# A change to a kernel

A Trainium2 kernel in raw Bass. Each change is traced through the code before it is run; then its result is given, and at the end why.

## The inputs

From the reference program:

~~~python
D_MODEL = 1024
BATCH = 1
SEQ = 1024
DEPTH = 1
DEC_BATCH = 8
DEC_SEQ = 4
PAST_LEN = 8192
PAGE_SIZE = 128
D_CONV = D_MODEL // 2
D_POOL = D_MODEL - D_CONV
D_MIX = D_CONV + D_POOL
CONV_WIDTH = 31
CONV_CTX = CONV_WIDTH - 1
CONV_HEADS = 8
POOL_WINDOWS = (2, 4, 8, 16)
N_POOL_GROUPS = len(POOL_WINDOWS)
POOL_GROUP = D_POOL // N_POOL_GROUPS
POOL_CTX = max(POOL_WINDOWS) - 1
N_MEM = 256
X_HEADS = 4
X_HEAD_DIM = D_MODEL // X_HEADS
D_FF = 4 * D_MODEL
LN_EPS = 1e-5
DN_ALPHA = (2.0 * DEPTH) ** 0.25
DN_BETA = (8.0 * DEPTH) ** -0.25
kernel_name = "hybrid_conv_pool_xattn_decoder_step"
_drawn_inputs = setup_inputs
def setup_inputs(seed: int = 0) -> dict:
    key = jax.random.key(seed)
    ks = iter(jax.random.split(key, 40))
    nrm = lambda shape, scale: jax.random.normal(next(ks), shape, jnp.float32) * scale
    d_in = 2 * D_CONV + D_POOL
    return {
        "x_prompt": nrm((BATCH, SEQ, D_MODEL), 1.0),
        "x_sample": nrm((DEC_BATCH, DEC_SEQ, D_MODEL), 1.0),
        "mem_prompt": nrm((BATCH, N_MEM, D_MODEL), 1.0),
        "cache_mem_k": nrm((DEPTH, DEC_BATCH, N_MEM, X_HEADS, X_HEAD_DIM), 1.0),
        "cache_mem_v": nrm((DEPTH, DEC_BATCH, N_MEM, X_HEADS, X_HEAD_DIM), DN_BETA),
        "state_conv": nrm((DEPTH, DEC_BATCH, CONV_CTX, D_CONV), 0.5),
        "state_pool": nrm((DEPTH, DEC_BATCH, POOL_CTX, D_POOL), 1.0),
        "w_in": nrm((DEPTH, D_MODEL, d_in), D_MODEL ** -0.5),
        "b_in": nrm((DEPTH, d_in), 0.02),
        "conv_w": nrm((DEPTH, CONV_WIDTH, D_CONV), CONV_WIDTH ** -0.5),
        "conv_b": nrm((DEPTH, D_CONV), 0.02),
        "gn_g": 1.0 + nrm((DEPTH, D_CONV), 0.02),
        "gn_b": nrm((DEPTH, D_CONV), 0.02),
        "pool_w": nrm((DEPTH, N_POOL_GROUPS, POOL_GROUP, POOL_GROUP), POOL_GROUP ** -0.5),
        "pool_scale": 1.0 + nrm((DEPTH, D_POOL), 0.1),
        "w_out": nrm((DEPTH, D_MIX, D_MODEL), D_MIX ** -0.5 * DN_BETA),
        "ln1_g": 1.0 + nrm((DEPTH, D_MODEL), 0.02),
        "ln1_b": nrm((DEPTH, D_MODEL), 0.02),
        "xq_w": nrm((DEPTH, D_MODEL, D_MODEL), D_MODEL ** -0.5),
        "xk_w": nrm((DEPTH, D_MODEL, D_MODEL), D_MODEL ** -0.5),
        "xv_w": nrm((DEPTH, D_MODEL, D_MODEL), D_MODEL ** -0.5 * DN_BETA),
        "xo_w": nrm((DEPTH, D_MODEL, D_MODEL), D_MODEL ** -0.5 * DN_BETA),
        "ln2_g": 1.0 + nrm((DEPTH, D_MODEL), 0.02),
        "ln2_b": nrm((DEPTH, D_MODEL), 0.02),
        "w1": nrm((DEPTH, D_MODEL, D_FF), D_MODEL ** -0.5),
        "b1": nrm((DEPTH, D_FF), 0.02),
        "w2": nrm((DEPTH, D_FF, D_MODEL), D_FF ** -0.5 * DN_BETA),
        "b2": nrm((DEPTH, D_MODEL), 0.02),
        "ln3_g": 1.0 + nrm((DEPTH, D_MODEL), 0.02),
        "ln3_b": nrm((DEPTH, D_MODEL), 0.02),
    }
def setup_inputs(seed=0):
    import zlib
    import numpy as np
    out = dict(_drawn_inputs(seed))
    spreads = {}
    factors = {'b_in': 2.689,
     'conv_b': 6.293,
     'gn_g': 21.4,
     'gn_b': 22.128,
     'ln1_g': 2.729,
     'ln1_b': 2.741,
     'ln2_g': 2.706,
     'ln2_b': 2.747,
     'b1': 4.62,
     'b2': 18.826,
     'ln3_g': 7.581,
     'ln3_b': 8.015,
     'pool_scale': 3.84}
    for name, (base, spread) in spreads.items():
        noise = np.random.default_rng([zlib.crc32(name.encode()), seed]).standard_normal(out[name].shape)
        drawn = base * np.exp(spread * noise) if base else spread * noise
        out[name] = __import__('jax').numpy.asarray(drawn.astype(out[name].dtype))
    for name, factor in factors.items():
        out[name] = (out[name] * factor).astype(out[name].dtype)
    return out
~~~

## The kernel

This version passes the check below. Parts that the changes do not touch are left out, as marked.

~~~python
from contextlib import ExitStack
import concourse.bass as bass
from concourse import mybir
P = 128
D = 1024
NB = D // P
TP = 1024
SB, ST = 8, 4
TS = SB * ST
T = TP + TS
D_CONV = 512
CB = D_CONV // P
# ... lines 13 to 16 left out
PCTX = 15
NMEM = 256
HEADS = 4
FF = 4096
FFG = 4
GB = FF // P // FFG
ALPHA = 2.0 ** 0.25
SCALE = 256.0 ** -0.5
EPS = 1e-5
CHUNKS = ((0, 384), (384, 768), (768, 1056))
TILES = tuple(128 * t for t in range(8)) + (T - P,)
NT = len(TILES)
PIECES = [(slice(k, k + 2), *CHUNKS[0]) for k in range(0, NB, 2)]
PIECES += [(slice(k, k + 4), *c) for c in CHUNKS[1:] for k in range(0, NB, 4)]
SLAB = NB * P
EXT = TP + CTX
DEXT = ST + CTX
PEXT = TP + PCTX
DPEXT = ST + PCTX
# ... lines 36 to 43 left out
for _name, _n in (("conv_w", CB * TAPS), ("b_in", 12), ("conv_b", 4), ("gn_g", 4), ("gn_b", 4), ("pool_scale", 4),
                  ("ln1_g", 8), ("ln1_b", 8), ("ln2_g", 8), ("ln2_b", 8), ("ln3_g", 8), ("ln3_b", 8),
                  ("b1", 32), ("b2", 8), ("ramp", 4 * 16), ("eps", 1), ("half", 62)):
# ... lines 47 to 51 left out
SIX = {b: 1 for b in range(6)}
LN_MEAN = {6: 2, 7: 1}
ROWS = (NB, NB, NB - 1)
SUMMED = (0, 7, 14, 20)
E2_LAST = (("E2L", 2), ("E2L", 5), ("E2M", 0), ("E2M", 3), ("E2L", 2), ("E2L", 5), ("E2N", 7), ("E2M", 3))
def times(n, banks):
    return {b: n * k for b, k in banks.items()}
LINEAR = (times(4, SIX), (2, 5))
SCORE, TURNED, VALUES, DSCORE, DTURNED, DPICK = (6, 7, 0), (1, 4), (2, 5), 3, 5, 2
BY_CHUNK = {2: 0}
UP = FF // P
S_ST = S_FF + UP
# ... lines 64 to 66 left out
VU = (UP - NB) // 2
# ... lines 68 to 74 left out
HT = T // 2
FORMS = ("11", "s2", "s1", "s3", "s4", "12", "22")
FORM_HIGHS = (0, 2, 5, 6, 3, 1, 4)
KEPT = UP - NB
# ... lines 79 to 87 left out
def mapped(banks):
    return {ATT_BANKS[b]: n for b, n in banks.items()}
ONE_BANK = ({0: 4, 3: 4}, (0, 3))
HALVES = (times(4, {0: 1, 1: 1, 3: 1, 4: 1}), ())
MEAN_AT = ((6, 7, 4, 5), (3, 6, 7, 4), (4, 5, 6, 7))
RSTD_AT = ((4, 5, 6, 7), (4, 5, 6, 7), (1, 2, 6, 7))
ONE_EACH = [{b: 1 for b in at} for at in (*MEAN_AT, *RSTD_AT)]
E1_STAGE = ("E1", "E1B", "E1C", "E1D")
STAGES = [("IN", times(6, SIX), (2, 5)), ("K", *ONE_BANK), ("V", {0: 1, 1: 1, 3: 1, 4: 1}, (3, 4)),
          ("PM", {b: 3 for b in POOL_BANKS}, ()), ("E1", SIX, (5,)), ("GM", {6: 1}, ()),
          ("M0", ONE_EACH[0], ()), ("M1", ONE_EACH[1], ()), ("M2", ONE_EACH[2], ()), ("E1B", SIX, (5,)), ("GV", {6: 1}, ()),
          ("R0", ONE_EACH[3], ()), ("E1C", SIX, (5,)), ("R1", ONE_EACH[4], ()), ("E1D", SIX, (5,)), ("R2", ONE_EACH[5], ()),
          ("E2", *HALVES), ("E2L", {2: 2, 5: 2}, (5,)), ("C1", LN_MEAN, ()), ("T1", SIX, ()),
          ("E2M", {0: 1, 3: 2}, (3,)), ("E2N", {7: 1}, ()),
          ("XQ", *LINEAR), ("ATT", {6: 6, 7: 5, 0: 5, 1: 8, 4: 8, 2: 8, 5: 8}, ()), ("DS", {DSCORE: 1}, (DSCORE,)),
          ("C2", {6: 1, 7: 1}, ()), ("DEC", {DTURNED: 1, DPICK: 1, 6: 2, 7: 2}, tuple(range(8))),
# ... lines 104 to 110 stand in the diff
    FREED[_name], FILLED[_name] = dict(_n), dict(_f)
    for _b, _k in _uses.items():
        _n[_b] += _k
        _f[_b] += 0 if _b in _silent else _k
def decoder_step(nc, hidden, xT, memT, slabs, pool_w, params, consts, conv_state, pool_state, dec_kv,
                 yT, kT, v_out, conv_p, conv_s, pool_p, pool_s):
    f32, f32r = mybir.dt.float32, mybir.dt.float32r
    ALU = mybir.AluOpType
    ACT = mybir.ActivationFunctionType
    AX = mybir.AxisListType.X
    ctx = ExitStack()
    BASE = 16512
    O_XH = BASE
# ... lines 124 to 126 left out
    O_KV = O_W + 6 * SLAB * 4
# ... lines 128 to 156 left out
    dkv = at("dec_kv", [P, 3, ST, 512], f32, O_XH)
# ... lines 158 to 164 left out
    gsel = at("gn_select", [P, 6, P // 2], f32, O_S + 2048)
    parts = [s[:, k, 0:TP] for k in range(2)] + [at("tap_part", [P, TP], f32, O_KV + 2 * T * 4)[:]]
    sums = at("window_sums", [P, 2, T], f32, O_KV)
    acc = at("ffn_sum", [P, NB, T], f32, O_KV)
    relu = at("relu", [P, 2, T], f32, O_KV + NB * T * 4)
    s3 = at("ln3_scratch", [P, 4, T], f32, O_XH)
# ... lines 171 to 199 left out
    inv128, inv_d, ident = con[:, 0:P], con[:, P:2 * P], con[:, 2 * P:3 * P]
    def col(name, i=0, n=1):
        c = COLS[name] + i
        return par[:, c:c + n] if isinstance(c, int) else par[:, bass.ds(c, n)]
    banks = ctx.enter_context(nc.psum_tensor("bank", [P, 8, 512], f32))
    ps = [banks[:, b, :] for b in range(8)]
    conv_sum = banks[:, 6:8, :].rearrange("p b n -> p (b n)")
    sems = {}
    def sem(name):
        if name not in sems:
            sems[name] = ctx.enter_context(nc.semaphore(name))
        return sems[name]
    full = [sem(f"bank_full{b}") for b in range(8)]
    free = [sem(f"bank_free{b}") for b in range(8)]
    split_done, used = sem("split_done"), sem("slab_used")
    class Own:
        def __init__(self, eng, name):
            self.eng, self.sem, self.n = eng, sem(name), 0
        def done(self, ins):
            ins.then_inc(self.sem, 1)
            self.n += 1
            return self.n
        def wait(self, n=None):
            self.eng.wait_ge(self.sem, self.n if n is None else n)
        def link(self, ins):
            self.done(ins)
            self.wait()
# ... lines 227 to 235 left out
    def over_blocks(ap, n=NB):
        return ap.unsqueeze(1).broadcast_to([P, n, ap.shape[-1]])
    def slab_arrived(eng, stage, n, p, c, i, last=2):
# ... lines 239 to 241 left out
        else:
            eng.wait_ge(full[b], FILLED[stage][b] + i + 1)
# ... lines 244 to 286 left out
    def _(sp):
# ... lines 288 to 345 left out
        sp.wait_ge(full[VALUES[1]], FILLED["ATT"][VALUES[1]] + 8)
# ... lines 347 to 351 left out
        def hidden_out(j):
# ... lines 353 to 355 left out
            sp.dma_start(hidden[:, UP + j, :], block_high(j).bitcast(f32)).then_inc(sem(f"hidden_out{p}"), 16)
# ... lines 357 to 434 left out
    def _(pool):
        high_done = sem("high_done")
        own = Own(pool, "pool_own")
# ... lines 438 to 440 left out
        def split(n, p, turn, own=0, slots=(wh, wl), freed=None, at=None):
# ... lines 442 to 483 left out
        def gated(i):
# ... lines 485 to 489 left out
            pool.tensor_tensor(qf[:, i, CTX + a:EXT], s[:, 3, a:TP], s[:, 2, a:TP], ALU.mult).then_inc(sem("u_done"), 1)
            pool.tensor_tensor(conv_dec(i)[:, :, CTX:DEXT], by_request(s[:, 3, TP:T]), by_request(s[:, 2, TP:T]),
                               ALU.mult).then_inc(sem("u_done"), 1)
# ... lines 493 to 498 left out
        def widen(g, w):
# ... lines 500 to 505 left out
            if w == 1:
                pool.sem_inc(sem("tokens_read"), 1)
        def sample_products(i):
# ... lines 509 to 519 left out
            own.wait()
            pool.sem_inc(sem("sample_products"), 1)
        def window_mean(g):
# ... lines 523 to 534 left out
            pool.sem_inc(sem("delta_done"), 1)
# ... lines 536 to 538 left out
        def tap_add(products, out, part):
            pool.wait_ge(sem("tap_product_k_full"), products)
            own.done(pool.tensor_tensor(parts[out], parts[out], parts[part], ALU.add))
            own.wait()
            pool.sem_inc(sem("tap_added"), 1)
# ... lines 544 to 550 left out
        for g, wn in enumerate(WINDOWS):
            pool.tensor_scalar(col("pool_scale", g), col("pool_scale", g), 1.0 / wn, None, ALU.mult).then_inc(sem("scale_set"), 1)
# ... lines 553 to 609 left out
        pool.tensor_scalar(minus128[:], inv128, -1.0, None, ALU.mult).then_inc(sem("minus_set"), 1)
        def out_split_low(n):
            slot = n % 2
            pool.wait_ge(sem("out_w_high"), n - S_E2)
            pool.sem_inc(high_done, 1)
# ... lines 615 to 621 left out
        def squares_added(c, lo, hi):
            a, z = CHUNKS[c]
            for j in range(lo, hi):
                pool.wait_ge(sem("row_squared"), NB * c + j + 1)
                if j > 1:
                    pool.wait_ge(sem("row_added"), SUMMED[c] + j - 1)
                pool.tensor_tensor(s[:, 1, a:z], s[:, 1, a:z], squares[:, j % 4, a:z], ALU.add).then_inc(sem("row_added"), 1)
# ... lines 629 to 644 left out
        pool.sem_inc(high_done, 1)
# ... lines 646 to 649 left out
        pool.sem_inc(high_done, 1)
# ... lines 651 to 655 left out
        for c, (a, z) in enumerate(CHUNKS):
            if c < 2:
                pool.wait_ge(full[3 + c], FILLED["XQ"][3 + c] + 4)
            else:
                pool.wait_ge(used, S_XQ + 8)
            for b in range(2):
                ins = pool.tensor_tensor(xf[:, b, a:z], xh[:, b, a:z].bitcast(f32), xl[:, b, a:z].bitcast(f32), ALU.add)
                ins.then_inc(sem("x_restored") if c == 2 else sem("x_piece_restored"), 1)
# ... lines 664 to 669 left out
        for h in range(HEADS):
            part = [q[:, 2 * h:2 * h + 2, j, TP:T].bitcast(f32).rearrange("p f (n t) -> p f n t", n=SB) for j in range(2)]
            pool.tensor_tensor(qz[:, 2 * h:2 * h + 2, :, h * ST:(h + 1) * ST], part[0], part[1], ALU.add)\
# ... lines 673 to 676 left out
        for b in VALUES:
            pool.wait_ge(full[b], FILLED["ATT"][b] + 8)
# ... lines 679 to 697 left out
        def ff_low(j):
            pool.wait_ge(sem("out_w_high"), N_BY_ACT + j + 1)
            pool.sem_inc(high_done, 1)
# ... lines 701 to 710 left out
        pool.sem_inc(high_done, 2)
# ... lines 712 to 745 left out
                    form_low(G, 4 + i // 3)
        for j in range(2):
            pool.wait_ge(sem("late_w_high"), j + 1)
            pool.tensor_tensor(wl[:, j, :], raw[:, j, :], wh[:, j, :].bitcast(f32), ALU.subtract).then_inc(split_done, 1)
        for j in range(2, NB):
            pool.wait_ge(sem("late_w_high"), j + 1)
            pool.tensor_tensor(late_low[:, j - 2, :], raw[:, j % 2, :], late_high[:, j - 2, :].bitcast(f32), ALU.subtract)\
                .then_inc(split_done, 1)
        for c, (a, z) in enumerate(CHUNKS):
            for j in range(1, ROWS[c]):
                pool.wait_ge(sem("row_squared"), 24 + (NB * c + j + 1))
                if j > 1:
                    pool.wait_ge(sem("row_added"), 20 + (SUMMED[c] + j - 1))
# ... lines 759 to 764 stand in the diff
        for i, j in enumerate(BY_POOL):
            pool.wait_ge(sem("tail_centred"), i + 1)
            pool.tensor_tensor(acc[:, j, a:z], acc[:, j, a:z], s3[:, 0, a:z], ALU.mult).then_inc(sem("tail_scaled"), 1)
    @block.tensor
    def _(pe):
        def take(b, n):
            if not (isinstance(n, int) and n == 0):
                pe.wait_ge(free[b], n)
        def product(out, w_high, w_low, x_high, x_low, first, last):
            pe.matmul(out, w_high, x_high, start=first, stop=False)
            pe.matmul(out, w_high, x_low, start=False, stop=False)
            return pe.matmul(out, w_low, x_high, start=False, stop=last)
        def slab_chunk(stage, p, c, i, parts, a, z, ready, signal, slots=(wh, wl), slot=None):
            b = 3 * p + c
            slot = p if slot is None else slot
            take(b, FREED[stage][b] + i)
            for k in range(NB):
                if ready:
                    ready(c, k)
                w = slice(k * P, (k + 1) * P)
# ... lines 785 to 820 left out
        with pe.Fori(0, 4) as i:
            for p in range(2):
                pe.wait_ge(sem("split_half"), 2 * i + p + 1)
                take(3 * p, FREED["K"][3 * p] + i)
                for k in range(NB):
                    if k == 4:
                        pe.wait_ge(split_done, S_K + 2 * i + p + 1)
                    w = slice(k * P, (k + 1) * P)
                    last = product(ps[3 * p][:, 0:NMEM], wh[:, p, w], wl[:, p, w], mem[:, 0, k], mem[:, 1, k], k == 0, k == 7)
                last.then_inc(used, 1)
        def pool_map(g):
# ... lines 832 to 834 left out
            for c, (a, z) in enumerate(CHUNKS):
                turn, b = divmod(3 * g + c, 4)
                b = POOL_BANKS[b]
                take(b, FREED["PM"][b] + turn)
# ... lines 839 to 844 left out
        for i in range(2):
            for n in range(4):
                p = n % 2
                pe.wait_ge(sem("split_half"), S_V - S_K + 4 * i + n + 1)
                for mt in range(2):
                    b = 3 * mt + i
                    if n == 0:
                        take(b, FREED["V"][b])
                    if mt == 1 and i == 1:
                        pool_map(n)
                    m = slice(mt * P, (mt + 1) * P)
                    for k in range(2):
                        if mt == 0 and k == 1:
                            pe.wait_ge(split_done, S_V + 4 * i + n + 1)
                        w = slice(k * 512, (k + 1) * 512)
# ... lines 860 to 898 left out
        def gn_spread(stage, c, at_banks, row):
# ... lines 900 to 902 left out
            for i, b in enumerate(at_banks):
                rows = slice(32 * i, 32 * i + 32)
                pe.matmul(ps[b][:, 0:z - a], gsel[rows, 2 * c:2 * c + 2, :], s[rows, row, 0:z - a], start=True, stop=True,
                          tile_position=(32 * i, 0)).then_inc(full[b], 1)
# ... lines 907 to 914 left out
        pe.wait_ge(sem("gn_select"), CB)
# ... lines 916 to 935 left out
        def ln_stats(n, c):
# ... lines 937 to 942 left out
            elif n == 1:
                pe.wait_ge(sem("row_summed"), SUMMED[c + 1])
                pe.wait_ge(sem("row_joined"), NB * (c + 1))
# ... lines 946 to 956 left out
            elif n == 1:
                pe.wait_ge(sem("row_squared"), NB * (c + 1))
                pe.wait_ge(sem("row_added"), SUMMED[c + 1])
# ... lines 960 to 1179 left out
        for j, c in W1_ORDER:
# ... lines 1181 to 1183 left out
            slab_chunk("W1", p, c, j // 2, x_parts, *CHUNKS[c], x_normed(2) if j == 0 else None, used if c == 2 else full[3 * p + c],
# ... lines 1185 to 1187 left out
        def up_product(f):
# ... lines 1189 to 1193 left out
            if f < 4:
                for n in (2 * k, 2 * k + 1):
                    take(n, FREED["UP"][n])
# ... lines 1197 to 1203 left out
            for c in range(2):
                t = slice(c * HT // 2, (c + 1) * HT // 2)
                for kb in range(4):
                    w = slice(kb * P, (kb + 1) * P)
# ... lines 1208 to 1213 left out
        pairs("W1B", S_FF + 4, 0, 2, x_parts)
        def unit_product(U, i):
# ... lines 1216 to 1220 left out
            if f < 4:
                for n in (2 * k, 2 * k + 1):
                    take(n, FREED["ST"][n])
            else:
                pe.wait_ge(sem("st_added"), f - 3)
            for c in range(2):
                out = ps[2 * k + c][:, 0:HT // 2]
                t = slice(c * HT // 2, (c + 1) * HT // 2)
                for kb in range(2):
                    w = slice(kb * P, (kb + 1) * P)
# ... lines 1231 to 1239 left out
        def down_chunk(j, c):
# ... lines 1241 to 1247 left out
            take(b, FREED["W2"][b] + j // 2)
            for k in range(NB):
                if j == 0:
                    hidden_ready(c, k)
                w = slice(k * P, (k + 1) * P)
                last = product(ps[b][:, 0:z - a], high[:, slot, w], low[:, slot, w], *q_parts(k, a, z), k == 0, k == NB - 1)
            last.then_inc(used if c == 2 else full[b], 1)
        def pivot_3(c):
# ... lines 1256 to 1258 left out
            if c:
                pe.wait_ge(sem("row_summed"), 20 + (SUMMED[c]))
            take(b, FREED["C3"][b] + c // 2)
            pe.matmul(ps[b][:, 0:z - a], inv128, acc[:, 0, a:z], start=True, stop=True).then_inc(full[b], 1)
        def stats_3(c):
            a, z = CHUNKS[c]
            mean, var = ps[c][:, 0:z - a], ps[3 + c][:, 0:z - a]
            take(c, FREED["T3"][c])
            whole = c < 2
            pe.wait_ge(sem("row_summed"), 20 + (SUMMED[c + 1]))
            means = pe.matmul(mean, inv_d, s3[:, 0, a:z], start=True, stop=whole)
            pe.wait_ge(sem("row_added"), 20 + (SUMMED[c + 1]))
            take(3 + c, FREED["T3"][3 + c])
            variances = pe.matmul(var, inv_d, s3[:, 1, a:z], start=True, stop=whole)
            pe.wait_ge(sem("row_joined"), 24 + (NB * (c + 1)))
            if not whole:
                means = pe.matmul(mean, inv_d, acc[:, NB - 1, a:z], start=False, stop=True)
            means.then_inc(full[c], 1)
            pe.wait_ge(sem("row_squared"), 24 + (NB * (c + 1)))
# ... lines 1278 to 1283 stand in the diff
                if j == 1:
# ... lines 1285 to 1291 stand in the diff
        def first_high(p):
            act.wait_ge(sem(f"raw_in{p}"), 16)
            act.copy(wh[:, p, :], raw[:, p, :]).then_inc(sem("in_w_high"), 1)
        first_high(0)
        for i, (f, a, z) in enumerate(PIECES):
            if i == 4:
                first_high(1)
            act.wait_ge(sem(f"x_in{i}"), 16)
            act.copy(xh[:, f, a:z], xf[:, f, a:z]).then_inc(sem("x_high"), 1)
        act.wait_ge(sem("mem_in"), 16)
        act.copy(mem[:, 0], memf[:, 1]).then_inc(sem("mem_high"), 1)
        act.wait_ge(sem("const_in"), 32)
        def in_high(n):
            p = n % 2
            act.wait_ge(sem(f"raw_in{p}"), 16 * (n // 2 + 1))
            act.wait_ge(used, n - 1)
            act.copy(wh[:, p, :], raw[:, p, :]).then_inc(sem("in_w_high"), 1)
        def gate_part(i, n, j, func, bias):
            p = n % 2
            for c, (a, z) in enumerate(CHUNKS):
                b = slab_arrived(act, "IN", n, p, c, n // 2)
                act.activation(s[:, j, a:z], ps[b][:, 0:z - a], func, bias=col("b_in", bias)).then_inc(free[b], 1)
# ... lines 1314 to 1319 left out
        def conv_outputs(i):
# ... lines 1321 to 1323 left out
            act.dma_start(conv_s[:, i], conv_dec(i)[:, :, ST:DEXT]).then_inc(sem(f"conv_out{i}"), 16)
        def pool_inputs(g):
            n = POOLED[g]
            p, turn = n % 2, n // 2
            for c, (a, z) in enumerate(CHUNKS):
                b = slab_arrived(act, "IN", n, p, c, turn)
                zp = min(z, TP)
                ins = act.activation(qf[:, CB + g, PCTX + a:PCTX + zp], ps[b][:, 0:zp - a], ACT.Identity,
                                     bias=col("b_in", 2 * CB + g))
                if z > TP:
                    own.done(ins)
                    ins = act.activation(pool_dec(g)[:, :, PCTX:DPEXT], by_request(ps[b][:, zp - a:z - a]),
                                         ACT.Identity, bias=col("b_in", 2 * CB + g))
                ins.then_inc(free[b], 1)
                if z > TP:
                    own.wait()
                    act.wait_ge(free[b], FREED["IN"][b] + turn + 1)
        def pool_outputs(g):
# ... lines 1342 to 1347 left out
            act.dma_start(pool_s[:, g], pool_dec(g)[:, :, ST:DPEXT]).then_inc(sem(f"pool_out{g}"), 16)
# ... lines 1349 to 1352 left out
        def slab_high(n):
# ... lines 1354 to 1357 left out
            for a in range(2):
                act.copy(halves(wh, p)[:, a], raw_slots[k][:, a]).then_inc(sem("mem_w_high"), 1)
        def tap_product(i, n, part):
            act.activation(parts[part], qf[:, i, APART[i][n]:APART[i][n] + TP], ACT.Copy,
                           scale=col("conv_w", TAPS * i + APART[i][n])).then_inc(sem("tap_product_k_full"), 1)
# ... lines 1363 to 1407 left out
        for j in range(NB):
            slab_high(S_K + 2 + j)
            b = slab_arrived(act, "K", S_K + j, j % 2, 0, j // 2, last=0)
            act.copy(kf[:, j, :], ps[b][:, 0:NMEM]).then_inc(sem("tap_product_k_full"), 1)
            act.copy(kh[:, j, :], ps[b][:, 0:NMEM]).then_inc(free[b], 1)
# ... lines 1413 to 1416 left out
        def pool_high(g):
            turn, b = divmod(3 * g + 2, 4)
            b = POOL_BANKS[b]
            act.wait_ge(full[b], FILLED["PM"][b] + turn + 1)
            for c, (a, z) in enumerate(CHUNKS):
                turn, b = divmod(3 * g + c, 4)
                b = POOL_BANKS[b]
                act.wait_ge(full[b], FILLED["PM"][b] + turn + 1)
                act.activation(q[:, CB + g, 0, a:z], ps[b][:, 0:z - a], ACT.Copy, scale=col("pool_scale", g))\
                    .then_inc(sem("mix_high"), 1)
        def v_part(i):
            act.wait_ge(used, S_V + 4 * (i + 1))
            act.wait_ge(full[i], FILLED["V"][i] + 1)
            w = slice(i * 512, (i + 1) * 512)
            for mt in range(2):
                b = 3 * mt + i
                ins = act.copy(vf[:, mt, w], ps[b][:])
                if i == 0:
                    ins.then_inc(free[b], 1)
                else:
                    ins.then_inc(sem("v_full"), 1)
                    act.copy(vh[:, mt, w], ps[b][:]).then_inc(free[b], 1)
# ... lines 1439 to 1449 left out
        for mt in range(2):
            act.copy(vh[:, mt, 0:512], vf[:, mt, 0:512]).then_inc(sem("v_full"), 1)
        act.wait_ge(sem("v_full"), 4)
        act.dma_start(v_out, vf[:]).then_inc(sem("v_out"), 16)
        for i in range(CB):
            rows = slice(32 * i, 32 * i + 32)
            act.copy(gsel[rows], ident[rows, 32 * i:32 * i + 6].unsqueeze(2).broadcast_to([32, 6, P // 2])).then_inc(sem("gn_select"), 1)
        row = slice(0, CHUNKS[0][1])
        act.wait_ge(full[6], FILLED["GM"][6] + 1)
        act.copy(s[:, 1, row], ps[6][:, row]).then_inc(free[6], 1)
        act.wait_ge(free[6], FREED["GM"][6] + 1)
        act.sem_inc(sem("gn_mean"), 1)
        for c, (a, z) in enumerate(CHUNKS):
            for i, b in enumerate(MEAN_AT[c]):
                act.wait_ge(free[b], FREED[f"M{c}"][b] + 1)
                act.activation(qf[:, i, T + a:T + z], qf[:, i, a:z], ACT.Square).then_inc(sem("gn_sq"), 1)
        act.wait_ge(full[6], FILLED["GV"][6] + 1)
        act.activation(s[:, 0, row], ps[6][:, row], ACT.Sqrt, bias=col("eps")).then_inc(free[6], 1)
        def gn_outputs(c):
            a, z = CHUNKS[c]
            for i in range(CB + 1):
# ... lines 1471 to 1475 left out
                if i:
                    act.wait_ge(sem("gn_out"), CB * c + i)
                    act.copy(q[:, i - 1, 0, a:z], qf[:, i - 1, T + a:T + z]).then_inc(sem("mix_high"), 1)
        def out_high_half(n):
# ... lines 1480 to 1487 left out
            act.copy(high, raw[:, slot, :]).then_inc(sem("out_w_high"), 1)
# ... lines 1489 to 1493 left out
        def ln_1():
            def first(c):
# ... lines 1496 to 1499 left out
                act.copy(first_round[:, a:z], xf[:, 0, a:z]).then_inc(sem("first_round"), 1)
            def square(c, lo, hi):
                a, z = CHUNKS[c]
                for j in range(lo, hi):
                    act.wait_ge(sem("row_joined"), NB * c + j + 1)
                    if j > 4:
                        act.wait_ge(sem("row_added"), SUMMED[c] + j - 4)
                    act.activation(squares[:, j % 4, a:z] if j else s[:, 1, a:z], xf[:, j, a:z], ACT.Square)\
                        .then_inc(sem("row_squared"), 1)
            mean_square, std, affine = ln_parts(1, s)
# ... lines 1510 to 1535 left out
        def ln_parts(n, scr, x=xf):
            def mean_square(c):
                a, z = CHUNKS[c]
                act.wait_ge(full[c], FILLED[f"T{n}"][c] + 1)
                act.activation(scr[:, 0, a:z], ps[c][:, 0:z - a], ACT.Square).then_inc(sem("ln_mean_sq"), 1)
            def std(c):
                a, z = CHUNKS[c]
                act.wait_ge(sem("ln_var"), 3 * (n - 1) + c + 1)
                y = ps[3 + c][:, 0:z - a]
                act.activation(y, y, ACT.Sqrt, bias=col("eps")).then_inc(sem("ln_std"), 1)
            def affine(c, half):
                a, z = CHUNKS[c]
                for j in range(4 * half, 4 * half + 5):
                    if j < 4 * half + 4:
                        if j % 2 == 0:
                            act.wait_ge(sem("ln_scaled"), 4 * c + 12 * (n - 1) + j // 2 + 1)
                        act.activation(x[:, j, a:z], x[:, j, a:z], ACT.Identity, scale=col(f"ln{n}_g", j),
                                       bias=col(f"ln{n}_b", j)).then_inc(sem("x_norm"), 1)
                    if j > 4 * half and n < 3:
                        act.wait_ge(sem("x_norm"), NB * (3 * (n - 1) + c) + j)
                        act.copy(xh[:, j - 1, a:z], xf[:, j - 1, a:z]).then_inc(sem("x_norm_high"), 1)
# ... lines 1557 to 1566 left out
        def ln_chunks(n, scr):
            mean_square, std, affine = ln_parts(n, scr)
# ... lines 1569 to 1574 left out
            def late_square(k):
# ... lines 1576 to 1581 left out
                act.activation(out, xf[:, SECOND[k], a:z], ACT.Square).then_inc(sem("ln_sq_late"), 1)
            def ff_high(j):
# ... lines 1584 to 1586 left out
                act.copy(keep_high[:, 2 + j, :] if j < 2 else wh[:, p, :], raw[:, p, :]).then_inc(sem("out_w_high"), 1)
# ... lines 1588 to 1639 left out
        def prob_t_high(i, hh):
            for t in range(2):
                b = TURNED[t]
                act.wait_ge(full[b], FILLED["ATT"][b] + 2 * i + hh + 1)
                if i:
                    act.wait_ge(full[VALUES[1]], FILLED["ATT"][VALUES[1]] + 2 * i + hh - 1)
                act.copy(pth[:, hh, :, t * P:(t + 1) * P], ps[b][:].rearrange("p (j n) -> p j n", j=4))\
                    .then_inc(sem("prob_t_high"), 1)
        def o_high(i, hh):
            for j in range(2):
                b = VALUES[j]
                act.wait_ge(full[b], FILLED["ATT"][b] + 2 * i + hh + 1)
# ... lines 1652 to 1672 left out
        for g in range(2):
            y = ps[DSCORE][:, g * NMEM:(g + 1) * NMEM]
            act.activation(y, y, ACT.Exp, bias=small[:, 48 + g:49 + g], accum_out=small[:, 50 + g:51 + g]).then_inc(sem("dec_exp"), 1)
        def dec_prob_t():
            act.wait_ge(sem("dec_pt_full"), 1)
            act.copy(dpt[:].rearrange("p m n -> p (m n)"), ps[DTURNED][:]).then_inc(free[DTURNED], 1)
        def dec_out(g, half):
# ... lines 1680 to 1682 left out
            act.copy(dout[:, half * 512:(half + 1) * 512], ps[6 + half][:]).then_inc(free[6 + half], 1)
        def pivot_kept(stage, c, b):
            a, z = CHUNKS[c]
            act.wait_ge(full[b], FILLED[stage][b] + 1)
            act.copy(s[:, 2, a:z], ps[b][:, 0:z - a]).then_inc(free[b], 1)
        def square_12(j):
# ... lines 1689 to 1692 left out
            act.activation(s[:, 3 if j else 1, 0:z], xf[:, j, 0:z], ACT.Square).then_inc(sem("ln_sq"), 1)
# ... lines 1694 to 1706 left out
        act.copy(q[:, :, 0, TP:T], ps[DPICK][:, 0:NMEM].rearrange("p (f n) -> p f n", n=TS)).then_inc(sem("o_high"), 1)
# ... lines 1708 to 1710 left out
        def form_high(G, *which):
            for i in which:
# ... lines 1713 to 1716 left out
                act.copy(forms_high[G % 2][:, i], forms_full[G % 2][:, i]).then_inc(sem("form_high"), 1)
        def w_form_high(U, i):
# ... lines 1719 to 1727 left out
            act.copy(wh_forms[:, f % 8, :], weight_source(U, i)).then_inc(sem("w_form_high"), 1)
        def up_high_out(j, squares_before):
            act.wait_ge(sem("square"), squares_before)
            act.copy(block_high(j), relu[:, j % 2, :]).then_inc(sem("unit_high"), 1)
# ... lines 1732 to 1735 left out
        def sum_begin(*blocks):
            for j in blocks:
                act.activation(acc[:, j, :], xh[:, j, :].bitcast(f32), ACT.Identity, scale=ALPHA, bias=col("b2", j)).then_inc(sem("sum_begun"), 1)
        def x_high(k):
            act.wait_ge(sem("form_sums"), k + 1)
            act.copy(xs_high[:, k], xs_full[:, k]).then_inc(sem("form_high"), 1)
        def up_high(f):
# ... lines 1743 to 1752 left out
            act.copy(wh_up[:, f % 4, :], up_source(V, i)).then_inc(sem("w_form_high"), 1)
        def up_copy(V):
# ... lines 1755 to 1757 left out
            act.copy(by_banks(up_part[:, 0, :]), pair(7 * V)).then_inc(sem("up_read"), 1)
        def up_relu(V, q, n, p, a):
# ... lines 1760 to 1763 left out
            act.activation(by_banks(y), pair(7 * V + q), ACT.Relu, bias=col("b1", 2 * V + p)).then_inc(sem("up_read"), 1)
            act.wait_ge(sem("up_read"), 5 * V + UP_READ[q])
            act.activation(y, y, ACT.Square).then_inc(sem("square"), 1)
# ... lines 1767 to 1822 left out
        def late_w_high(j):
# ... lines 1824 to 1826 left out
            if j < 2:
                act.copy(wh[:, j, :], raw[:, j, :]).then_inc(sem("late_w_high"), 1)
# ... lines 1829 to 1831 left out
            act.copy(late_high[:, j - 2, :], raw[:, j % 2, :]).then_inc(sem("late_w_high"), 1)
        def square_3(c, lo, hi):
            a, z = CHUNKS[c]
            for j in range(lo, hi):
                act.wait_ge(sem("row_joined"), 24 + (NB * c + j + 1))
                if j >= 3:
                    act.wait_ge(sem("row_added"), 20 + (SUMMED[c] + j - 2))
                act.activation(s3[:, 2 + j % 2 if j else 1, a:z], acc[:, j, a:z], ACT.Square).then_inc(sem("row_squared"), 1)
        mean_square, std, affine = ln_parts(3, s3, acc)
        late_w_high(0)
        late_w_high(1)
        late_w_high(2)
        late_w_high(3)
        late_w_high(4)
        for j in range(3):
            square_3(0, j, j + 1)
            late_w_high(5 + j)
        square_3(0, 3, NB)
        for c in (1, 2):
            square_3(c, 0, 3)
# ... lines 1852 to 1870 stand in the diff
            else:
                act.wait_ge(sem("ln_scaled"), 32 + j // 2 + 1)
            act.activation(acc[:, j, a:z], acc[:, j, a:z], ACT.Identity, scale=col("ln3_g", j), bias=col("ln3_b", j))\
                .then_inc(sem("y_by_act"), 1)
    @block.vector
    def _(dve):
        own = Own(dve, "dve_own")
        stt, tt, ts = dve.scalar_tensor_tensor, dve.tensor_tensor, dve.tensor_scalar
        def first_low(p):
            dve.wait_ge(sem("in_w_high"), p + 1)
            tt(wl[:, p, :], raw[:, p, :], wh[:, p, :].bitcast(f32), ALU.subtract).then_inc(split_done, 1)
        first_low(0)
        for i, (f, a, z) in enumerate(PIECES):
# ... lines 1884 to 1891 left out
        def tap(i, k):
            u, w = qf[:, i, k:k + TP], col("conv_w", TAPS * i + k)
            if k == 0:
                dve.wait_ge(sem("u_done"), 2 * (i + 1))
                return ts(conv_sum, u, w, col("conv_b", i), ALU.mult, ALU.add)
            out = qf[:, i, 0:TP] if k == TAPS - 1 else conv_sum
            return stt(out, u, w, conv_sum, ALU.mult, ALU.add)
        def sample_conv(i):
# ... lines 1900 to 1902 left out
            for h in range(2):
                ins = dve.tensor_reduce(out[:, 2 * h:2 * h + 2], sample_part(i, h), AX, ALU.add)
                if h == 0:
                    own.done(ins)
                else:
                    ins.then_inc(sem("conv_kept"), 1)
            own.wait()
# ... lines 1910 to 1919 left out
        def mix_low(g):
            for c, (a, z) in enumerate(CHUNKS):
                b = POOL_BANKS[(3 * g + c) % 4]
                dve.wait_ge(sem("mix_high"), 3 * g + c + 1)
                stt(q[:, CB + g, 1, a:z], ps[b][:, 0:z - a], col("pool_scale", g), q[:, CB + g, 0, a:z].bitcast(f32),
                    ALU.mult, ALU.subtract).then_inc(free[b], 1)
# ... lines 1926 to 1929 left out
            dve.sem_inc(sem("mix_low"), 1)
        def e1_join(j, *chunks):
            dve.wait_ge(sem("x_restored"), j + 1)
            for c in chunks:
# ... lines 1934 to 1937 left out
                else:
                    dve.wait_ge(full[b], FILLED[E1_STAGE[j // 2]][b] + 1)
                stt(xf[:, j, a:z], xf[:, j, a:z], ALPHA, ps[b][:, 0:z - a], ALU.mult, ALU.add).then_inc(free[b], 1)
        for i in range(CB - 1):
            conv(i)
        def gn_centre(c):
            a, z = CHUNKS[c]
            for i, b in enumerate(MEAN_AT[c]):
                dve.wait_ge(full[b], FILLED[f"M{c}"][b] + 1)
                tt(qf[:, i, a:z], qf[:, i, a:z], ps[b][:, 0:z - a], ALU.subtract).then_inc(free[b], 1)
        def gn_scale(c):
            a, z = CHUNKS[c]
            for i, b in enumerate(RSTD_AT[c]):
                dve.wait_ge(full[b], FILLED[f"R{c}"][b] + 1)
                dve.wait_ge(free[MEAN_AT[c][i]], FREED[f"M{c}"][MEAN_AT[c][i]] + 1)
                tt(qf[:, i, a:z], qf[:, i, a:z], ps[b][:, 0:z - a], ALU.mult).then_inc(free[b], 1)
# ... lines 1954 to 1977 left out
        dve.reciprocal(s[:, 0, row], s[:, 0, row]).then_inc(sem("gn_rstd"), 1)
# ... lines 1979 to 1992 left out
        def norm_parts(n, scr, x=xf):
            i0 = 3 * (n - 1)
            def variance(c):
                a, z = CHUNKS[c]
                dve.wait_ge(full[3 + c], FILLED[f"T{n}"][3 + c] + 1)
                dve.wait_ge(sem("ln_mean_sq"), i0 + c + 1)
                if n == 2 and c == 2:
                    dve.wait_ge(sem("ln_d_late"), NB)
                elif n == 1:
                    dve.wait_ge(sem("row_joined"), NB * (c + 1))
                elif n == 3:
                    dve.wait_ge(sem("row_joined"), 24 + (NB * (c + 1)))
                else:
                    dve.wait_ge(sem("ln_d7"), BY_CHUNK[n] + c + 1)
                y = ps[3 + c][:, 0:z - a]
                tt(y, y, scr[:, 0, a:z], ALU.subtract).then_inc(sem("ln_var"), 1)
            def centre(c, h):
                a, z = CHUNKS[c]
                dve.wait_ge(full[c], FILLED[f"T{n}"][c] + 1)
                x4 = x[:, 4 * h:4 * h + 4, a:z]
                ins = tt(x4, x4, over_blocks(ps[c][:, 0:z - a], 4), ALU.subtract)
                if h == 0:
                    own.done(ins)
                else:
                    ins.then_inc(free[c], 1)
                    dve.wait_ge(free[c], FREED[f"T{n}"][c] + 1)
            def invert(c):
                a, z = CHUNKS[c]
                dve.wait_ge(sem("ln_std"), i0 + c + 1)
                own.link(dve.reciprocal(ps[3 + c][:, 0:z - a], ps[3 + c][:, 0:z - a]))
            def scale(c, h):
                a, z = CHUNKS[c]
                for j in (4 * h, 4 * h + 2):
                    x2 = x[:, j:j + 2, a:z]
                    tt(x2, x2, over_blocks(ps[3 + c][:, 0:z - a], 2), ALU.mult).then_inc(sem("ln_scaled"), 1)
                if h == 1:
                    dve.wait_ge(sem("ln_scaled"), 12 * (n - 1) + 4 * (c + 1))
                    dve.sem_inc(free[3 + c], 1)
# ... lines 2031 to 2041 left out
        def ln_last(n, scr, join, late):
# ... lines 2043 to 2049 left out
            variance, centre, invert, scale = norm_parts(n, scr)
# ... lines 2051 to 2085 left out
        def ln_1():
            variance, centre, invert, scale = norm_parts(1, s)
            def join(j, c):
# ... lines 2089 to 2095 left out
                else:
                    dve.wait_ge(full[b], FILLED[stage][b] + turn + 1)
                tt(xf[:, j, a:z], xf[:, j, a:z], ps[b][:, 0:z - a], ALU.add).then_inc(free[b], 1)
                dve.wait_ge(free[b], FREED[stage][b] + turn + 1)
                if j:
                    dve.sem_inc(sem("row_joined"), 1)
            def shift_first(c):
                a, z = CHUNKS[c]
                b = 6 + c % 2
                dve.wait_ge(full[b], FILLED["C1"][b] + c // 2 + 1)
                tt(xf[:, 0, a:z], xf[:, 0, a:z], ps[b][:, 0:z - a], ALU.add).then_inc(sem("row_joined"), 1)
            def add(j, c):
                a, z = CHUNKS[c]
                y = ps[6 + c % 2][:, 0:z - a]
                dve.wait_ge(sem("row_joined"), NB * c + j + 1)
                if j > 1:
                    dve.wait_ge(sem("row_summed"), SUMMED[c] + j - 1)
                tt(y if j < ROWS[c] - 1 else s[:, 0, a:z], y if j > 1 else xf[:, 0, a:z], xf[:, j, a:z], ALU.add)\
                    .then_inc(sem("row_summed"), 1)
                if j == ROWS[c] - 1:
                    dve.wait_ge(sem("row_summed"), SUMMED[c + 1])
                    dve.sem_inc(free[6 + c % 2], 1)
# ... lines 2118 to 2199 left out
        def normalise(t):
            for j in range(2):
# ... lines 2202 to 2205 left out
                for i in range(2):
                    h = 2 * j + i
                    ins = ts(prob[:, t % 2, h * NMEM:(h + 1) * NMEM], ps[b][:, i * NMEM:(i + 1) * NMEM],
# ... lines 2209 to 2262 left out
        for g in range(2):
            ins = ts(dprob[:, g, :], ps[DSCORE][:, g * NMEM:(g + 1) * NMEM], small[:, 52 + g:53 + g], None, ALU.mult)
# ... lines 2265 to 2271 left out
        def xo_join(j, c):
# ... lines 2273 to 2278 left out
            else:
                dve.wait_ge(full[b], FILLED["XO1"][b] + j // 2)
            stt(xf[:, j, a:z], xf[:, j, a:z], ALPHA, ps[b][:, 0:z - a], ALU.mult, ALU.add).then_inc(free[b], 1)
# ... lines 2282 to 2295 left out
        def join_late(k):
# ... lines 2297 to 2299 left out
            stt(xf[:, j, a:z], xf[:, j, a:z], ALPHA, ps[b][:, 0:z - a], ALU.mult, ALU.add).then_inc(free[b], 1)
            dve.wait_ge(free[b], FREED["XO2"][b] + k // 4 + 1)
            if k == 0:
                dve.sem_inc(sem("ln_y_late"), 1)
# ... lines 2304 to 2315 left out
        for j in range(NB - 2):
# ... lines 2317 to 2320 left out
            if j == 0:
                dve.sem_inc(sem("ln_y"), 1)
# ... lines 2323 to 2331 left out
        dve.sem_inc(sem("o_low"), 1)
# ... lines 2333 to 2378 left out
        def join(u, i):
            first, sixth, seventh = sums_1[:, u, :], sums_6[:, u, :], sums_7[:, u, :]
            c11, c12 = acc[:, u, 0:HT], acc[:, 4 + u, 0:HT]
            dve.wait_ge(sem("st_added"), 7 * (NU - UNITS + u) + min(i + 1, 2))
            if i == 0:
                tt(c11, c11, first, ALU.add).then_inc(sem("sums_joined"), 1)
            elif i == 1:
                tt(sixth, sixth, first, ALU.add).then_inc(sem("sums_joined"), 1)
# ... lines 2387 to 2441 left out
        def sum_set(j):
            dve.wait_ge(sem("sum_begun"), j + 1)
            ins = stt(acc[:, j, :], xl[:, j, :].bitcast(f32), ALPHA, acc[:, j, :], ALU.mult, ALU.add)
            if j >= UNITS:
                own.link(ins)
                ins = tt(acc[:, j, 0:HT], acc[:, j, 0:HT], acc[:, j, HT:T], ALU.subtract)
            ins.then_inc(sem("acc_set"), 1)
# ... lines 2449 to 2503 left out
        variance, centre, invert, scale = norm_parts(3, s3, acc)
        def block_3(c, j):
# ... lines 2506 to 2509 left out
            b = slab_arrived(dve, "W2", LATE + j, j % 2, c, j // 2)
            tt(acc[:, j, a:z], acc[:, j, a:z], ps[b][:, 0:z - a], ALU.add).then_inc(free[b], 1)
            dve.wait_ge(free[b], FREED["W2"][b] + j // 2 + 1)
            if j == 0:
                dve.sem_inc(sem("ln3_first"), 1)
                return
            if j == 1:
                dve.wait_ge(full[6 + c % 2], FILLED["C3"][6 + c % 2] + c // 2 + 1)
            for i in ((0, 1) if j == 1 else (j,)):
                tt(acc[:, i, a:z], acc[:, i, a:z], pivot, ALU.subtract).then_inc(sem("row_joined"), 1)
            dve.wait_ge(sem("row_joined"), 24 + (NB * c + j + 1))
            if j < ROWS[c]:
                if j > 1:
                    dve.wait_ge(sem("row_summed"), 20 + (SUMMED[c] + j - 1))
                tt(total if j < ROWS[c] - 1 else s3[:, 0, a:z], total if j > 1 else acc[:, 0, a:z], acc[:, j, a:z], ALU.add)\
                    .then_inc(sem("row_summed"), 1)
            if j == NB - 1:
                dve.wait_ge(sem("row_summed"), 20 + (SUMMED[c + 1]))
                dve.sem_inc(free[6 + c % 2], 1)
# ... lines 2529 to 2534 left out
        for c in (1, 2):
            blocks_3(c, 0, 3)
            variance(c - 1)
            centre(c - 1, 0)
            blocks_3(c, 3, 4)
            invert(c - 1)
            blocks_3(c, 4, 5)
            scale(c - 1, 0)
            blocks_3(c, 5, 6)
            centre(c - 1, 1)
            blocks_3(c, 6, 7)
            if c == 1:
                scale(c - 1, 1)
            blocks_3(c, 7, NB)
# ... lines 2549 to 2563 stand in the diff
    ctx.close()
def kernel(x_prompt, x_sample, mem_prompt, cache_mem_k, cache_mem_v, state_conv, state_pool,
           w_in, b_in, conv_w, conv_b, gn_g, gn_b, pool_w, pool_scale, w_out,
           ln1_g, ln1_b, xq_w, xk_w, xv_w, xo_w, ln2_g, ln2_b, w1, b1, w2, b2, ln3_g, ln3_b):
    import numpy as np
    import concourse.bacc as bacc
    from concourse import mybir as mb
    from concourse.bass_utils import run_bass_kernel_spmd as run
    def feature_major(a):
        a = np.asarray(a)
        return a.reshape(a.shape[0], -1, P).transpose(2, 1, 0)
    def blocks(w, k=NB):
        w = np.asarray(w)
        return w.reshape(k, P, -1, P).transpose(2, 1, 0, 3).reshape(-1, P, k * P)
# ... lines 2578 to 2587 left out
    halves = up[:UP - NB].reshape(VU, 2, P, 2, SLAB // 2).transpose(0, 3, 2, 1, 4).reshape(2 * VU, P, SLAB)
    ff = [up[UP - NB:UP - NB + 4], halves, up[UP - NB + 4:], quarters, blocks(down[GROUPS * 4 * P:])]
# ... lines 2590 to 2621 left out
    args["hidden"] = nc.dram_tensor("hidden", (P, UP + NB, T), mb.dt.float32, kind="Internal").ap()
# ... lines 2623 to 2632 left out
    return (y[:TP].reshape(1, TP, D), y[TP:].reshape(SB, ST, D), k, v, cp, cs, pp, pss)
~~~

## The check

Each version is built for the chip and then run in the instruction-level simulator with its race detector on. The run must end, and the outputs must be finite and agree with the reference within bounds. A version can fail by a data race, a semaphore race, a deadlock, NaN or inf, wrong values, a read of memory that it has not written, or a refusal by the build. The simulator fills memory that was never written with NaN and refuses most reads of bytes that still belong to an earlier tile.

## Change 1, to the kernel above

~~~diff
--- before.py
+++ after.py
@@ -104,7 +104,7 @@
           ("XO0", {0: 1, 1: 1, 3: 1, 4: 1}, (1, 4)), ("XO1", {0: 3, 1: 3, 3: 3, 4: 3}, ()), ("C2L", {2: 1}, ()),
           ("XO2", {b: 2 for b in LATE_BANKS}, LATE_BANKS),
           ("T2", SIX, ())]
-STAGES += [("W1", times(2, SIX), (2, 5)), ("UP", {}, ()), ("W1B", times(2, SIX), (2, 5)), ("ST", {}, ()), ("W2", *LINEAR), ("C3", LN_MEAN, ()), ("T3", SIX, ())]
+STAGES += [("W1", times(2, SIX), (2, 5)), ("UP", {}, ()), ("W1B", times(2, SIX), (2, 5)), ("ST", {}, ()), ("W2", *LINEAR), ("C3", LN_MEAN, ()), ("T3", SIX, ()), ("S3", {3: 1, 4: 1, 5: 1, 6: 1}, (3, 4, 5))]
 FREED, FILLED = {}, {}
 _n, _f = {b: 0 for b in range(8)}, {b: 0 for b in range(8)}
 for _name, _uses, _silent in STAGES:
@@ -759,6 +759,7 @@
                 pool.tensor_tensor(s3[:, 1, a:z], s3[:, 1, a:z], s3[:, 2 + j % 2, a:z], ALU.add).then_inc(sem("row_added"), 1)
         a, z = CHUNKS[2]
         pool.wait_ge(sem("tail_mean"), 1)
+        pool.wait_ge(full[5], FILLED["T3"][5] + 1)
         for j in BY_POOL:
             pool.tensor_tensor(acc[:, j, a:z], acc[:, j, a:z], s3[:, 2, a:z], ALU.subtract).then_inc(sem("tail_centred"), 1)
         pool.wait_ge(sem("tail_rstd"), 1)
@@ -1278,6 +1279,33 @@
             if not whole:
                 variances = pe.matmul(var, inv_d, s3[:, 3, a:z], start=False, stop=True)
             variances.then_inc(full[3 + c], 1)
+        def stats_last():
+            a, z = CHUNKS[2]
+            q = (z - a) // 4
+            take(2, FREED["T3"][2])
+            pe.wait_ge(sem("row_summed"), 20 + SUMMED[3])
+            pe.matmul(ps[2][:, 0:z - a], inv_d, s3[:, 0, a:z], start=True, stop=False)
+            pe.wait_ge(sem("row_joined"), 24 + NB * 3)
+            pe.matmul(ps[2][:, 0:z - a], inv_d, acc[:, NB - 1, a:z], start=False, stop=True).then_inc(full[2], 1)
+            take(5, FREED["T3"][5])
+            pe.wait_ge(sem("row_added"), 20 + SUMMED[3])
+            for o, first, last in ((0, s3[:, 0], acc[:, NB - 1]), (q, s3[:, 1], s3[:, 3])):
+                if o:
+                    pe.wait_ge(sem("row_squared"), 24 + NB * 3)
+                for rows, start in ((first, True), (last, False)):
+                    for i in range(4):
+                        ins = pe.matmul(ps[5][32 * i:32 * i + 32, o:o + q], inv_d[:, 0:32], rows[:, a + q * i:a + q * (i + 1)],
+                                        start=start, stop=not start, tile_position=(0, 32 * i))
+            ins.then_inc(full[5], 1)
+            for b in (3, 4, 6):
+                take(b, FREED["S3"][b])
+            pe.wait_ge(sem("gn_select"), 2 * CB)
+            pe.wait_ge(sem("tail_inverted"), 1)
+            for i in range(4):
+                rows = slice(32 * i, 32 * i + 32)
+                ins = pe.matmul(ps[3 + i][:, 0:q], s3[rows, 3, 0:P], s3[rows, 0, a + 2 * q:a + 3 * q], start=True, stop=True,
+                                tile_position=(32 * i, 0))
+            ins.then_inc(full[6], 1)
         for c in range(3):
             for j in range(NB):
                 down_chunk(j, c)
@@ -1285,7 +1313,7 @@
                     pivot_3(c)
                     if c:
                         stats_3(c - 1)
-        stats_3(2)
+        stats_last()
     @block.scalar
     def _(act):
         own = Own(act, "act_own")
@@ -1852,19 +1880,28 @@
             mean_square(c - 1)
             std(c - 1)
             square_3(c, 3, 6)
+            if c == 2:
+                act.wait_ge(sem("row_added"), 20 + SUMMED[1])
+                act.wait_ge(full[3], FILLED["T3"][3] + 1)
+                for i in range(4):
+                    rows = slice(32 * i, 32 * i + 32)
+                    act.copy(s3[rows, 3, 0:P], ident[rows, 32 * i:32 * i + 1].broadcast_to([32, P])).then_inc(sem("gn_select"), 1)
             affine(c - 1, 0)
             square_3(c, 6, NB)
             if c == 1:
                 affine(c - 1, 1)
         a, z = CHUNKS[2]
-        mean_square(2)
-        act.wait_ge(sem("row_added"), 20 + (SUMMED[3]))
+        w4 = (z - a) // 4
+        act.wait_ge(full[2], FILLED["T3"][2] + 1)
+        act.wait_ge(sem("row_added"), 20 + SUMMED[3])
         act.copy(s3[:, 2, a:z], ps[2][:, 0:z - a]).then_inc(sem("tail_mean"), 1)
-        std(2)
+        act.wait_ge(full[5], FILLED["T3"][5] + 1)
+        act.activation(s3[:, 0, a:a + w4], ps[5][:, 0:w4], ACT.Square).then_inc(sem("ln_mean_sq"), 1)
+        act.wait_ge(sem("ln_var"), 9)
+        act.activation(s3[:, 0, a + w4:a + 2 * w4], ps[5][:, w4:2 * w4], ACT.Sqrt, bias=col("eps")).then_inc(sem("ln_std"), 1)
         affine(1, 1)
-        act.wait_ge(sem("tail_inverted"), 1)
-        act.wait_ge(sem("ln_var"), 9)
-        act.copy(s3[:, 0, a:z], ps[5][:, 0:z - a]).then_inc(sem("tail_rstd"), 1)
+        act.wait_ge(full[6], FILLED["S3"][6] + 1)
+        act.copy(s3[:, 0, a:z].rearrange("p (i n) -> p i n", i=4), banks[:, 3:7, 0:w4]).then_inc(sem("tail_rstd"), 1)
         for j in BY_ACT:
             if j in BY_POOL:
                 act.wait_ge(sem("tail_scaled"), BY_POOL.index(j) + 1)
@@ -2549,15 +2586,23 @@
         scale(1, 1)
         a, z = CHUNKS[2]
         n = NB - len(BY_POOL)
-        variance(2)
+        w4, h = (z - a) // 4, n // 2
+        dve.wait_ge(full[5], FILLED["T3"][5] + 1)
+        dve.wait_ge(sem("ln_mean_sq"), 9)
+        tt(ps[5][:, w4:2 * w4], ps[5][:, w4:2 * w4], s3[:, 0, a:a + w4], ALU.subtract).then_inc(sem("ln_var"), 1)
         dve.wait_ge(sem("tail_mean"), 1)
-        own.done(tt(acc[:, 0:n, a:z], acc[:, 0:n, a:z], over_blocks(ps[2][:, 0:z - a], n), ALU.subtract))
-        invert(2)
-        dve.sem_inc(sem("tail_inverted"), 1)
+        own.done(tt(acc[:, 0:h, a:z], acc[:, 0:h, a:z], over_blocks(ps[2][:, 0:z - a], h), ALU.subtract))
+        dve.wait_ge(sem("ln_std"), 9)
+        dve.reciprocal(s3[:, 0, a + 2 * w4:a + 3 * w4], s3[:, 0, a + w4:a + 2 * w4]).then_inc(sem("tail_inverted"), 1)
+        own.done(tt(acc[:, h:n, a:z], acc[:, h:n, a:z], over_blocks(ps[2][:, 0:z - a], n - h), ALU.subtract))
+        own.wait()
+        dve.wait_ge(full[6], FILLED["S3"][6] + 1)
         dve.wait_ge(sem("tail_rstd"), 1)
+        spread = banks[:, 3:7, 0:w4].unsqueeze(1).broadcast_to([P, 2, 4, w4])
         for j in range(0, n, 2):
             x2 = acc[:, j:j + 2, a:z]
-            tt(x2, x2, over_blocks(ps[5][:, 0:z - a], 2), ALU.mult).then_inc(sem("ln_scaled"), 1)
+            x2 = x2.rearrange("p j (i n) -> p j i n", i=4)
+            tt(x2, x2, spread, ALU.mult).then_inc(sem("ln_scaled"), 1)
         for j in BY_DVE:
             dve.wait_ge(sem("ln_scaled"), 32 + j // 2 + 1)
             ts(acc[:, j, a:z], acc[:, j, a:z], col("ln3_g", j), col("ln3_b", j), ALU.mult, ALU.add).then_inc(sem("y_by_dve"), 1)
~~~

### Trace

1. Hunks in order.
- STAGES: new stage "S3" on banks 3, 4, 5, 6; only full[6] counts as filled.
- pool: new wait on full[5] before the tail centring of acc.
- pe: `stats_last` replaces `stats_3(2)`. It puts the mean in bank 2, the packed mean and second moment in bank 5 (column tiles), and spreads rstd into banks 3 to 6 (row tiles). Semaphores: gn_select, tail_inverted, full[2], full[5], full[6].
- act, loop c == 2: a selector is written to s3[rows, 3, 0:128]; gn_select gains 4.
- act tail: Square and Sqrt on 72 columns of bank 5, and a copy of banks 3:7 into s3[:, 0, a:z].
- dve tail: variance on bank 5, reciprocal in s3, centring split in two, scaling from `banks[:, 3:7, 0:w4]`.

2. Numbers. Chunk 2 is a = 768, z = 1056, width 288, so q = w4 = 72. In s3 row 0, the mean square sits at 768:840, the std at 840:912 and rstd at 912:984. In bank 5 the mean sits at 0:72 and the second moment at 72:144.

3. Accumulation in bank 5. For o = 0, four start matmuls write quadrants 0 to 3 from s3[:, 0] slices 768+72i, then four accumulating ones add acc[:, 7]. For o = 72 the start matmuls come after the first group has ended. The Trainium skill, "PSUM — Partial Sum Buffer", states that a first matmul clears written-bits, not data, over the bank on its own quadrants, so columns 0:72 keep the mean. Each i has its own quadrant, so no two groups are open in one bank and quadrant. Output start partition 32i matches `tile_position=(0, 32 * i)`. Weights `inv_d[:, 0:32]` give 32 equal rows, so quadrant i holds tokens 768+72i onward.

4. Spread. Weights s3[rows, 3, 0:128] hold ident[32i+k, 32i], which is 1 for k = 0 only. The output at every partition is therefore s3[32i, 0, 912:984], the rstd of token group i, in bank 3+i. The four row tiles go to four different banks. The rearrange `p j (i n) -> p j i n` pairs group i with bank 3+i, the same grouping as step 3. Values agree with the old path.

5. Semaphore counts. gn_select reaches 4 from the `range(CB)` loop and 8 = 2*CB after the new copies. ln_mean_sq and ln_std have 6 from norms 1 and 2 plus 2 from chunks 0 and 1, so the new increments make 9; ln_var likewise. full[6] for "S3": "T3" does not use bank 6, and the last spread matmul makes FILLED+1. full[2] and full[5] each rise once, as "T3" counts.

6. Bank takes. FREED["S3"][3] = FREED["T3"][3]+1 is met by `dve.sem_inc(free[3 + c], 1)` in `scale(0, 1)`. Bank 4 is met by `scale(1, 1)`, which precedes the tail on dve. Bank 6 is met by the `j == NB - 1` increment in `block_3(2, 7)`. Bank 5 has no take. Its last readers are act's Square and Sqrt and dve's variance. The Sqrt increments ln_std to 9 (Square → ln_mean_sq → variance → ln_var → Sqrt), the reciprocal waits on it and increments tail_inverted, and pe waits on tail_inverted. That chain orders the overwrite.

7. Can act write the selector over s3[:, 3, 0:128] while chunk 0's square is still in use? Pool's add of chunk 0, j = 7, reads s3[:, 3, 0:384]; `row_added >= 20 + SUMMED[1]` = 27 covers it, and that add waited on act's own Square. Chunks 1 and 2 use columns 384 and up. Ordered.

8. Does the tail Square overwrite s3[:, 0, 768:840] under pe's reads? Both reads (bank 2 group and o = 0 group) precede the matmul that increments full[5], and act waits on full[5]. The Trainium skill, "TensorE: Matmul & The Clock Gate", states that matmuls start and end in program order. The copy into s3[:, 2, a:z] waits on row_added 40, covering pool's read of j = 6. The final copy into s3[:, 0, a:z] waits on full[6], which follows the spread's reads, the reciprocal and the variance's read. All close on printed waits.

9. Centring against pe's reads of acc[:, 7, a:z]. In the new code pe reads that block again in bank 5's o = 0 group, after full[2]. Pool waits on full[5] before writing its blocks. Dve writes acc[:, 0:h] after tail_mean and, earlier in its stream, `dve.wait_ge(full[5], ...)`; both halves follow that wait. Act's Square reads of acc: pe waits on row_squared 48 before the o = 72 group, so full[5] implies them. BY_POOL is left out; either owner of block 7 is covered.

10. Bank collisions between act and dve. Bank 2: act's copy increments tail_mean before dve reads. Bank 5: Square, variance and Sqrt are chained as in step 6. Banks 3:7: dve waits on tail_rstd, raised by act's copy, before its scaling. The second centring reads bank 2 while pe writes banks 3 to 6, which are different banks. Bank 6 held the pivot for chunk 2, released in step 6.

11. Same-engine order on dve. Removed with `invert(2)` is `own.link`, which waited for the centring. The new `own.wait()` covers both `own.done` centrings before the scaling reads acc. The halves 0:h and h:n are disjoint. The reciprocal reads columns written by act under ln_std and writes 912:984, last read by pe before full[5]. `block_3(2, 7)` writes are awaited by its row_joined and row_summed waits. Removed with `variance(2)` is the row_joined 48 wait, already implied by full[2].

12. Deadlock. Pe waits on tail_inverted; dve needs full[5] (raised earlier), ln_mean_sq, tail_mean and ln_std, all issued by act before `affine(1, 1)`. `affine(1, 1)` needs ln_scaled up to 32, given by `scale(1, 1)`. Act's new waits at c == 2 (row_added 27, full[3] for chunk 0) depend only on work done by the end of c == 1. Free of cycles.

13. Operand legality. The scaling has one PSUM input with four dimensions after the partition axis reduced to three free ones, [2, 4, 72], with bank step 512 and a zero step. The SBUF side has the same shape. The act copy reads four banks in one instruction; the printed `conv_sum` view spans banks too, and the Trainium skill, "Advanced Engine Details and Errata", states that trn2 can read several banks in one instruction. The matmul operands are fp32; whether fp32 column tiles carry a further limit the Trainium skill does not say. Every bank column read, 0:72, is written on all 128 partitions, so no unwritten byte is read.

14. Weighing. No certain fault was found in the waits, counts or values. The riskiest new access is the spread matmul overwriting bank 5 without a take, closed by `pe.wait_ge(sem("tail_inverted"), 1)` through ln_std. The residual risks are a build limit on fp32 column tiles and increments made by lines left out. The version is expected to pass.

Verdict before the run: it passes the check (chance of passing: 70 in 100).

### Result

The version passed the check. It also gave the right result on a Trainium2 chip.

## Why change 1 passed

A near version failed with a data race:

~~~text
PsumBankConflict: PSUM bank conflict (core 0): DVE READ(bank) and the earlier Activation READ(bank) both use PSUM bank 3, partitions 0-31, and nothing orders them: the earlier instruction is Activation instruction #995 and engine DVE is only synchronized with Activation instructions through #990.
Prior Instruction I-13378 : ACT TensorCopy wait:S[bank_full6]>=20 out=[dt.float32@ln3_scratch_82_set+768:[[4224, 128], [1, 288]]] in=[dt.float32@bank_set+1536:[[4096, 128], [512, 4], [1, 72]]]  update:S[tail_rstd]++1
[cut]
~~~

From that version to this one:

~~~diff
--- before.py
+++ after.py
@@ -2598,4 +2598,5 @@
         own.wait()
         dve.wait_ge(full[6], FILLED["S3"][6] + 1)
+        dve.wait_ge(sem("tail_rstd"), 1)
         spread = banks[:, 3:7, 0:w4].unsqueeze(1).broadcast_to([P, 2, 4, w4])
         for j in range(0, n, 2):
~~~

The tightest place is the spread rstd in `banks[:, 3:7, 0:w4]`, which two engines read: act copies it into `s3[:, 0, a:z]`, and dve uses it as `spread` in the scaling `tt`. Both wait on `full[6]`, which orders each after pe's writes but not against each other.

The deciding rule is in the Trainium skill, "PSUM — Partial Sum Buffer": two engines on one bank and quadrant at once collide, read against read included, and colliding readers mostly get wrong data. The message applies the same rule, so the two agree.

`dve.wait_ge(sem("tail_rstd"), 1)` keeps it right: act's copy itself raises `tail_rstd`, so dve reads only after the copy completes. Before the change, the same wait separated the two reads of `ps[5]`.

The near version lacks only that line. Its prior instruction I-13378 is act's copy: it waits on `bank_full6`, reads from offset 1536 (3 × 512, bank 3) in 4 banks of 72 columns, writes 288 columns at 768, and updates `tail_rstd`. The DVE instruction is cut from the message; it is likely the first scaling `tt`. No chip result is given for the near version (not run).

The trace in hindsight. Step 10 decided it: "dve waits on tail_rstd, raised by act's copy, before its scaling" is the line that the near version lacks. Step 14 ranked another access, the overwrite of bank 5, as riskiest.

False in step 13: "four dimensions after the partition axis"; `spread` is [P, 2, 4, 72], three after it. Also "Every bank column read, 0:72"; columns 72:144 of bank 5 are read too, written by the o = 72 group.

The build and the chip run settle the doubt on fp32 column tiles for these shapes. Step 5's six earlier increments and step 9's `BY_POOL` rested on left-out lines; the pass is consistent with both.

To carry over. When a change gives a PSUM bank two readers on different engines, check that one is ordered after the other's read, as here by a wait on a semaphore raised by that read. A shared wait on the matmul's semaphore does not keep them apart, and two reads of one bank and quadrant collide.
